# Residual-input DMA wait in the merge and routing block with a packed last token tile

A Trainium2 kernel in raw Bass, reviewed for correctness before it was run.

## The reference

~~~python
import math, functools
import jax, jax.numpy as jnp
from jax import lax
import numpy as np
D_MODEL = 1024
BATCH = 1
SEQ = 256
DEPTH = 1
DEC_BATCH = 8
DEC_SEQ = 8
PAST_LEN = 2048
PAGE_SIZE = 128
N_META = 16
HEAD_DIM = 64
A_WIDTH = D_MODEL // 2
A_HEADS = A_WIDTH // HEAD_DIM
B_WIDTH = D_MODEL // 2
B_HEADS = B_WIDTH // HEAD_DIM
W_LORA = 64
A_LORA = 64
G_LORA = 128
A_PROJ = 3 * A_WIDTH + W_LORA + A_LORA + G_LORA
B_PROJ = 3 * B_WIDTH + B_HEADS
P_TOTAL = A_PROJ + B_PROJ + 2 * D_MODEL
N_GROUPS = 4
EXP_PER_GROUP = 8
N_EXPERTS = N_GROUPS * EXP_PER_GROUP
TOP_K_IN_GROUP = 2
EXPERT_FF = D_MODEL // 4
Q_BLOCK = 128
RMS_EPS = 1e-6
GN_EPS = 64e-5
NEG_INF = -1e30
kernel_name = 'rwkv7_fox_gated_hier_moe_step'
def rms_norm(x, w):
    xf = x.astype(jnp.float32)
    y = xf * lax.rsqrt(jnp.mean(xf * xf, axis=-1, keepdims=True) + RMS_EPS)
    return (y * w.astype(jnp.float32)).astype(x.dtype)
def rwkv_scan(s0, r, w, k, v, kk, a):
    tm = lambda u: jnp.moveaxis(u.astype(jnp.float32), 1, 0)
    xs = (tm(r), tm(w), tm(k), tm(v), tm(kk), tm(kk * a))
    def step(s, inp):
        r_t, w_t, k_t, v_t, kk_t, b_t = inp
        sa = jnp.einsum('bhvk,bhk->bhv', s, kk_t)
        s = s * w_t[:, :, None, :] - sa[..., None] * b_t[:, :, None, :] + v_t[..., None] * k_t[:, :, None, :]
        return s, jnp.einsum('bhvk,bhk->bhv', s, r_t)
    s_fin, o = lax.scan(step, s0.astype(jnp.float32), xs)
    return s_fin, jnp.moveaxis(o, 0, 1)
def rwkv_branch(za, shift0, s0, p):
    b, t, _ = za.shape
    za_prev = jnp.concatenate([shift0[:, None, :].astype(za.dtype), za[:, :-1]], axis=1)
    zs = za + (za_prev - za) * p['mu']
    i1, i2, i3 = A_WIDTH, 2 * A_WIDTH, 3 * A_WIDTH
    i4 = i3 + W_LORA
    i5 = i4 + A_LORA
    r, k, v = zs[..., :i1], zs[..., i1:i2], zs[..., i2:i3]
    wl, al, gl = zs[..., i3:i4], zs[..., i4:i5], zs[..., i5:]
    log_w = -math.exp(-0.5) * jax.nn.sigmoid((p['w0'] + jnp.tanh(wl) @ p['w2']).astype(jnp.float32))
    a = jax.nn.sigmoid((p['a0'] + al @ p['a2']).astype(jnp.float32))
    g = (jax.nn.sigmoid(gl) @ p['g2']).astype(jnp.float32)
    heads = lambda u: u.astype(jnp.float32).reshape(b, t, A_HEADS, HEAD_DIM)
    kk = heads(k * p['k_k'])
    kk = kk * lax.rsqrt(jnp.maximum(jnp.sum(kk * kk, axis=-1, keepdims=True), 1e-24))
    k_mod = k.astype(jnp.float32) * (1.0 + (a - 1.0) * p['k_a'].astype(jnp.float32))
    rh, kh, vh, ah, wh = heads(r), heads(k_mod), heads(v), heads(a), jnp.exp(heads(log_w))
    s_fin, o = rwkv_scan(s0, rh, wh, kh, vh, kk, ah)
    mean = jnp.mean(o, axis=-1, keepdims=True)
    var = jnp.mean(jnp.square(o - mean), axis=-1, keepdims=True)
    o = (o - mean) * lax.rsqrt(var + GN_EPS)
    o = o * p['lnx_w'].astype(jnp.float32).reshape(A_HEADS, HEAD_DIM) + p['lnx_b'].astype(jnp.float32).reshape(A_HEADS, HEAD_DIM)
    bonus = jnp.sum(rh * kh * p['r_k'].astype(jnp.float32), axis=-1, keepdims=True) * vh
    out = ((o + bonus).reshape(b, t, A_WIDTH) * g).astype(za.dtype)
    return out, s_fin, za[:, -1]
def fox_features(zb, f_bias, q_norm, k_norm):
    b, t, _ = zb.shape
    heads = lambda u: u.reshape(b, t, B_HEADS, HEAD_DIM)
    q = rms_norm(heads(zb[..., :B_WIDTH]), q_norm)
    k = rms_norm(heads(zb[..., B_WIDTH:2 * B_WIDTH]), k_norm)
    v = heads(zb[..., 2 * B_WIDTH:3 * B_WIDTH])
    log_f = jax.nn.log_sigmoid((zb[..., 3 * B_WIDTH:] + f_bias).astype(jnp.float32))
    return q, k, v, log_f
def fox_attend(q, c_q, pos_q, k, v, c_k, pos_k):
    s = jnp.einsum('bqhd,bkhd->bhqk', q.astype(jnp.float32), k.astype(jnp.float32)) * (HEAD_DIM ** -0.5)
    s = s + jnp.swapaxes(c_q, 1, 2)[:, :, :, None] - jnp.swapaxes(c_k, 1, 2)[:, :, None, :]
    s = jnp.where(pos_k[None, :] <= pos_q[:, None], s, NEG_INF)
    pr = jax.nn.softmax(s, axis=-1)
    return jnp.einsum('bhqk,bkhd->bqhd', pr, v.astype(jnp.float32))
def fox_prompt(q, k, v, log_f):
    b, L = q.shape[0], q.shape[1]
    c = jnp.cumsum(log_f, axis=1)
    pos = jnp.arange(L)
    o_meta = fox_attend(q[:, :N_META], c[:, :N_META], pos[:N_META],
                        k[:, :N_META], v[:, :N_META], c[:, :N_META], pos[:N_META])
    n_blk = (L - N_META) // Q_BLOCK
    def one_block(i):
        start = N_META + i * Q_BLOCK
        qb = lax.dynamic_slice_in_dim(q, start, Q_BLOCK, axis=1)
        cb = lax.dynamic_slice_in_dim(c, start, Q_BLOCK, axis=1)
        return fox_attend(qb, cb, start + jnp.arange(Q_BLOCK), k, v, c, pos)
    o_blk = lax.map(one_block, jnp.arange(n_blk))
    o_real = jnp.moveaxis(o_blk, 0, 1).reshape(b, n_blk * Q_BLOCK, B_HEADS, HEAD_DIM)
    return jnp.concatenate([o_meta, o_real], axis=1)
def fox_sample(q, k, v, log_f, k_past, v_past, lf_past):
    past, t = k_past.shape[1], q.shape[1]
    lf_past = lf_past.astype(jnp.float32)
    r_past = lax.cumsum(lf_past, axis=1, reverse=True) - lf_past
    c_new = jnp.cumsum(log_f, axis=1)
    keys = jnp.concatenate([k_past, k.astype(k_past.dtype)], axis=1)
    vals = jnp.concatenate([v_past, v.astype(v_past.dtype)], axis=1)
    c_k = jnp.concatenate([-r_past, c_new], axis=1)
    return fox_attend(q, c_new, past + jnp.arange(t), keys, vals, c_k, jnp.arange(past + t))
def token_mixer(h, shift0, s0, attend, p):
    xn = rms_norm(h, p['ln1'])
    z = xn @ p['w_in']
    c1 = A_PROJ
    c2 = c1 + B_PROJ
    c3 = c2 + D_MODEL
    za, zb, ga, gb = z[..., :c1], z[..., c1:c2], z[..., c2:c3], z[..., c3:]
    oa, s_new, shift_new = rwkv_branch(za, shift0, s0, p)
    q, k, v, log_f = fox_features(zb, p['f_bias'], p['q_norm'], p['k_norm'])
    ob = attend(q, k, v, log_f)
    b, t, _ = h.shape
    ob = ob.reshape(b, t, B_WIDTH).astype(h.dtype)
    merged = jax.nn.sigmoid(ga) * (oa @ p['proj_a']) + jax.nn.sigmoid(gb) * (ob @ p['proj_b'])
    return (merged @ p['w_out']).astype(h.dtype), (k, v, log_f, s_new, shift_new)
def hier_moe(x, router_grp, router_exp, w1, w3, w2):
    shp = x.shape
    xt = x.reshape(-1, D_MODEL)
    n_tok = xt.shape[0]
    grp_prob = jax.nn.softmax((xt @ router_grp).astype(jnp.float32), axis=-1)
    gp, gi = lax.top_k(grp_prob, 1)
    exp_logits = (xt @ router_exp).astype(jnp.float32).reshape(n_tok, N_GROUPS, EXP_PER_GROUP)
    sel = jnp.take_along_axis(exp_logits, gi[:, :, None], axis=1)[:, 0]
    ev, ei = lax.top_k(sel, TOP_K_IN_GROUP)
    ew = jax.nn.softmax(ev, axis=-1) * gp
    eid = gi * EXP_PER_GROUP + ei
    combine = jnp.sum(jax.nn.one_hot(eid, N_EXPERTS, dtype=jnp.float32) * ew[..., None], axis=1)
    y = jnp.zeros((n_tok, D_MODEL), jnp.float32)
    for e in range(N_EXPERTS):
        hid = jax.nn.silu(xt @ w1[e]) * (xt @ w3[e])
        y = y + combine[:, e:e + 1] * (hid @ w2[e]).astype(jnp.float32)
    return y.astype(x.dtype).reshape(shp)
def setup_inputs(seed: int = 0) -> dict:
    key = jax.random.key(seed)
    keys = list(jax.random.split(key, 48))
    f32 = jnp.float32
    def nrm(shape, scale):
        return jax.random.normal(keys.pop(), shape, f32) * scale
    def gain(shape):
        return 1.0 + nrm(shape, 0.02)
    n_pages = PAST_LEN // PAGE_SIZE
    n_used = DEC_BATCH * n_pages
    n_phys = n_used + max(1, n_used // 4)
    f_center = jnp.linspace(1.0, 4.0, B_HEADS).astype(f32)
    inp = {}
    inp['x_prompt'] = nrm((BATCH, SEQ, D_MODEL), 1.0)
    inp['x_sample'] = nrm((DEC_BATCH, DEC_SEQ, D_MODEL), 1.0)
    inp['cache_k'] = nrm((DEPTH, n_phys, PAGE_SIZE, B_HEADS, HEAD_DIM), 1.0)
    inp['cache_v'] = nrm((DEPTH, n_phys, PAGE_SIZE, B_HEADS, HEAD_DIM), 1.0)
    inp['cache_logf'] = jax.nn.log_sigmoid(f_center + nrm((DEPTH, n_phys, PAGE_SIZE, B_HEADS), 1.0))
    inp['state_rwkv'] = nrm((DEPTH, DEC_BATCH, A_HEADS, HEAD_DIM, HEAD_DIM), 0.3)
    inp['state_shift'] = nrm((DEPTH, DEC_BATCH, A_PROJ), 1.0)
    inp['page_table'] = jax.random.permutation(keys.pop(), n_phys)[:n_used].reshape(DEC_BATCH, n_pages).astype(jnp.int32)
    inp['meta_tokens'] = nrm((N_META, D_MODEL), 1.0)
    inp['ln1_w'] = gain((DEPTH, D_MODEL))
    inp['w_in'] = nrm((DEPTH, D_MODEL, P_TOTAL), D_MODEL ** -0.5)
    inp['rwkv_mu'] = jax.random.uniform(keys.pop(), (DEPTH, A_PROJ), f32)
    inp['rwkv_w0'] = nrm((DEPTH, A_WIDTH), 0.5)
    inp['rwkv_w2'] = nrm((DEPTH, W_LORA, A_WIDTH), 0.5 * W_LORA ** -0.5)
    inp['rwkv_a0'] = nrm((DEPTH, A_WIDTH), 0.1)
    inp['rwkv_a2'] = nrm((DEPTH, A_LORA, A_WIDTH), 0.5 * A_LORA ** -0.5)
    inp['rwkv_g2'] = nrm((DEPTH, G_LORA, A_WIDTH), G_LORA ** -0.5)
    inp['rwkv_k_k'] = 0.85 + nrm((DEPTH, A_WIDTH), 0.05)
    inp['rwkv_k_a'] = 1.0 + nrm((DEPTH, A_WIDTH), 0.05)
    inp['rwkv_r_k'] = nrm((DEPTH, A_HEADS, HEAD_DIM), 0.1)
    inp['rwkv_lnx_w'] = gain((DEPTH, A_WIDTH))
    inp['rwkv_lnx_b'] = nrm((DEPTH, A_WIDTH), 0.02)
    inp['fox_q_norm'] = gain((DEPTH, HEAD_DIM))
    inp['fox_k_norm'] = gain((DEPTH, HEAD_DIM))
    inp['fox_f_bias'] = f_center + nrm((DEPTH, B_HEADS), 0.05)
    inp['proj_a'] = nrm((DEPTH, A_WIDTH, D_MODEL), A_WIDTH ** -0.5)
    inp['proj_b'] = nrm((DEPTH, B_WIDTH, D_MODEL), B_WIDTH ** -0.5)
    inp['w_out'] = nrm((DEPTH, D_MODEL, D_MODEL), D_MODEL ** -0.5)
    inp['ln2_w'] = gain((DEPTH, D_MODEL))
    inp['router_grp'] = nrm((DEPTH, D_MODEL, N_GROUPS), D_MODEL ** -0.5)
    inp['router_exp'] = nrm((DEPTH, D_MODEL, N_EXPERTS), D_MODEL ** -0.5)
    inp['exp_w1'] = nrm((DEPTH, N_EXPERTS, D_MODEL, EXPERT_FF), D_MODEL ** -0.5)
    inp['exp_w3'] = nrm((DEPTH, N_EXPERTS, D_MODEL, EXPERT_FF), D_MODEL ** -0.5)
    inp['exp_w2'] = nrm((DEPTH, N_EXPERTS, EXPERT_FF, D_MODEL), EXPERT_FF ** -0.5)
    inp['ln_f'] = gain((D_MODEL,))
    return inp
def reference(x_prompt, x_sample, cache_k, cache_v, cache_logf, state_rwkv, state_shift, page_table,
              meta_tokens, ln1_w, w_in, rwkv_mu, rwkv_w0, rwkv_w2, rwkv_a0, rwkv_a2, rwkv_g2,
              rwkv_k_k, rwkv_k_a, rwkv_r_k, rwkv_lnx_w, rwkv_lnx_b, fox_q_norm, fox_k_norm, fox_f_bias,
              proj_a, proj_b, w_out, ln2_w, router_grp, router_exp, exp_w1, exp_w3, exp_w2, ln_f):
    b_p = x_prompt.shape[0]
    b_s = x_sample.shape[0]
    n_pages = page_table.shape[1]
    past = n_pages * PAGE_SIZE
    meta = jnp.broadcast_to(meta_tokens[None].astype(x_prompt.dtype), (b_p, N_META, D_MODEL))
    hp = jnp.concatenate([meta, x_prompt], axis=1)
    hs = x_sample
    out_p = ([], [], [], [], [])
    out_s = ([], [], [], [], [])
    for l in range(DEPTH):
        p = {'ln1': ln1_w[l], 'w_in': w_in[l], 'mu': rwkv_mu[l], 'w0': rwkv_w0[l], 'w2': rwkv_w2[l],
             'a0': rwkv_a0[l], 'a2': rwkv_a2[l], 'g2': rwkv_g2[l], 'k_k': rwkv_k_k[l], 'k_a': rwkv_k_a[l],
             'r_k': rwkv_r_k[l], 'lnx_w': rwkv_lnx_w[l], 'lnx_b': rwkv_lnx_b[l], 'q_norm': fox_q_norm[l],
             'k_norm': fox_k_norm[l], 'f_bias': fox_f_bias[l], 'proj_a': proj_a[l], 'proj_b': proj_b[l],
             'w_out': w_out[l]}
        shift0 = jnp.zeros((b_p, A_PROJ), hp.dtype)
        s0 = jnp.zeros((b_p, A_HEADS, HEAD_DIM, HEAD_DIM), jnp.float32)
        mix_p, st_p = token_mixer(hp, shift0, s0, fox_prompt, p)
        hp = hp + mix_p
        k_past = cache_k[l][page_table].reshape(b_s, past, B_HEADS, HEAD_DIM)
        v_past = cache_v[l][page_table].reshape(b_s, past, B_HEADS, HEAD_DIM)
        lf_past = cache_logf[l][page_table].reshape(b_s, past, B_HEADS)
        attend_s = functools.partial(fox_sample, k_past=k_past, v_past=v_past, lf_past=lf_past)
        mix_s, st_s = token_mixer(hs, state_shift[l], state_rwkv[l], attend_s, p)
        hs = hs + mix_s
        for lst, arr in zip(out_p, st_p):
            lst.append(arr)
        for lst, arr in zip(out_s, st_s):
            lst.append(arr)
        if l == DEPTH - 1:
            hp = hp[:, N_META:]
        hp = hp + hier_moe(rms_norm(hp, ln2_w[l]), router_grp[l], router_exp[l], exp_w1[l], exp_w3[l], exp_w2[l])
        hs = hs + hier_moe(rms_norm(hs, ln2_w[l]), router_grp[l], router_exp[l], exp_w1[l], exp_w3[l], exp_w2[l])
    y_prompt = rms_norm(hp, ln_f)
    y_sample = rms_norm(hs, ln_f)
    k_p, v_p, lf_p, rw_p, sh_p = (jnp.stack(a, axis=0) for a in out_p)
    k_s, v_s, lf_s, rw_s, sh_s = (jnp.stack(a, axis=0) for a in out_s)
    return (y_prompt, y_sample, k_p, v_p, lf_p, rw_p, sh_p, k_s, v_s, lf_s, rw_s, sh_s)
_drawn_inputs = setup_inputs
def setup_inputs(seed=0):
    import zlib
    import numpy as np
    out = dict(_drawn_inputs(seed))
    spreads = {}
    factors = {'rwkv_k_k': 17.218,
     'rwkv_lnx_w': 8.0,
     'rwkv_lnx_b': 16.571,
     'fox_q_norm': 33.203,
     'ln_f': 7.503,
     'ln2_w': 4.8}
    for name, (base, spread) in spreads.items():
        noise = np.random.default_rng([zlib.crc32(name.encode()), seed]).standard_normal(out[name].shape)
        drawn = base * np.exp(spread * noise) if base else spread * noise
        out[name] = __import__('jax').numpy.asarray(drawn.astype(out[name].dtype))
    for name, factor in factors.items():
        out[name] = (out[name] * factor).astype(out[name].dtype)
    return out
~~~

## The kernel before

This version deadlocked:

~~~text
DeadlockException: Deadlock detected!
simulate(): machine quiescent with 52 timeline(s) still parked — deadlock:
  core 0 I-11134: parked on DeviceAcquire { device: Engine { engine: Activation, component: ISSUE_QUEUE }, role: OTHER, parts: DeviceParts { mask: 65535, mode: 0 } }
  core 0 I-8469: parked on SemWait { wait: SyncWait { sync_type: semaphore, id: 121, ant_name: Some("out_k"), wait_mode: sem_ge_imm, wait_value: Some(2), wait_reg: None }, receive_overhead_ns: 0 }
  core 0 I-8595: parked on DeviceAcquire { device: Engine { engine: PE, component: WAIT_STAGE }, role: OTHER, parts: DeviceParts { mask: 65535, mode: 0 } }
  core 0 I-8595: parked on SemWait { wait: SyncWait { sync_type: semaphore, id: 125, ant_name: Some("x2_ready"), wait_mode: sem_ge_imm, wait_value: Some(1), wait_reg: None }, receive_overhead_ns: 29 }
  core 0 I-8596: parked on DeviceAcquire { device: Engine { engine: PE, component: WAIT_STAGE }, role: OTHER, parts: DeviceParts { mask: 65535, mode: 0 } }
  core 0 I-8597: parked on DeviceAcquire { device: Engine { engine: PE, component: WAIT_STAGE }, role: OTHER, parts: DeviceParts { mask: 65535, mode: 0 } }
  core 0 I-8598: parked on DeviceAcquire { device: Engine { engine: PE, component: WAIT_STAGE }, role: OTHER, parts: DeviceParts { mask: 65535, mode: 0 } }
  core 0 I-8599: parked on DeviceAcquire { device: Engine { engine: PE, component: WAIT_STAGE }, role: OTHER, parts: DeviceParts { mask: 65535, mode: 0 } }
[cut]
~~~

Parts that the change does not touch are left out, as marked.

~~~python
import itertools
import math
import concourse.bass as bass
from concourse import mybir
from contextlib import ExitStack
DM, SEQ, NMETA, HD = 1024, 256, 16, 64
DB, DS = 8, 8
PAGE, NPAGES = 128, 16
AW = BW = DM // 2
NH = AW // HD
NPAIR = NH // 2
LORA, GL = 64, 128
AP_ = 3 * AW + 2 * LORA + GL
NG, EPG, FF = 4, 8, 256
NE = NG * EPG
LP = NMETA + SEQ
NS = DB * DS
T = LP + NS
P = 128
KT = DM // P
ROWS = [P, P, T - 2 * P]
NT = len(ROWS)
ATILES = AP_ // P
TM = T - NMETA
TROWS = [P, P, TM - 2 * P]
HALF = DM // 2
ZC = 1 + LP + DB * (1 + DS)
TW = NT * P
CH = 32
LAST = LP % CH
NCH = LP // CH + 1
DECAY = math.exp(-0.5)
RMS_EPS, GN_EPS, NEG = 1e-6, 64e-5, -1e30
SLOTS, SLOT = 8, 2048
CAP = 32
QE = P // CAP
NQD = NE // QE
MAXOV = 2 * (T - NMETA) // (CAP + 1)
# ... lines 39 to 41 left out
NPRM = ATILES + 28
# ... lines 43 to 68 left out
def build(nc, A, O):
    f32, i32 = mybir.dt.float32, mybir.dt.int32
    ALU, ACT, AX = mybir.AluOpType, mybir.ActivationFunctionType, mybir.AxisListType
# ... lines 72 to 74 left out
    def S(name):
        if name not in sems:
            sems[name] = nc.alloc_semaphore(name=name)
# ... lines 78 to 82 left out
    with ctx:
        NF = 53024
        arena = ctx.enter_context(nc.sbuf_tensor("arena", [P, NF], f32))
        pt_row = ctx.enter_context(nc.sbuf_tensor("pt_row", [1, DB * NPAGES], i32))
        pt_col = ctx.enter_context(nc.sbuf_tensor("pt_col", [P, 1], i32))
        bank = [ctx.enter_context(nc.psum_tensor(f"bank{i}", [P, 512], f32)) for i in range(8)]
# ... lines 89 to 148 left out
        UNITS = [(g, e) for g in range(NPAIR) for e in range(2)]
        NU = len(UNITS)
        vcol = lambda h: slice(2 * BW + h * HD, 2 * BW + (h + 1) * HD)
        PW = [P, P, NMETA]
# ... lines 153 to 165 left out
        gates_dram = nc.dram_tensor("gates_dram", (2 * (DM // P), P, TM), f32, kind="Internal").ap()
        NGT = 2 * (DM // P)
        GT_PRE, GT_LEVELS, GT_SAMPLES, GT_PAIRS = 6, 10, 12, 14
# ... lines 169 to 179 left out
        QUAD, FIRST = 3 * QE, len(wslot)
# ... lines 181 to 630 left out
        DIFF = {12: 0, 13: 1, 4: 2, 5: 3, 6: 4, 7: 5, 0: 6, 1: 7, 2: 8, 3: 9, 8: 10, 9: 11, 10: 12, 11: 13}
# ... lines 632 to 640 left out
        AL, BE, KA_, RH, VV = range(5)
# ... lines 642 to 868 left out
        SLOTS_OF = ((0, 2, 0), (0, 4, 2), (2, 4, 6))
        assert LP - 2 * P == LAST and NCH == 9
        with nc.Block("rwkv_pairs") as block:
# ... lines 872 to 926 left out
            def _(pe):
# ... lines 928 to 961 left out
                N_ = lambda g: lambda h, j, i: nn[strips[i], g, h, j, :]
                Q_ = lambda g, lo, hi: lambda h, j, i: qb[strips[i], g, h, j, lo:hi, :].rearrange("p a c -> p (a c)")
# ... lines 964 to 1185 left out
            def _(dve):
                ch = Chain(dve, S("w_dve"))
                TT, STT = nc.vector.tensor_tensor, nc.vector.scalar_tensor_tensor
# ... lines 1189 to 1298 left out
        NPOST = NGT - GT_PAIRS
# ... lines 1300 to 1459 left out
        gates_in = nc.alloc_semaphore(name="gates_in")
# ... lines 1461 to 1655 left out
        NHT = 2 * NT - 1
# ... lines 1657 to 1659 left out
        tga, tgb = (sp6(2, TM) for _ in range(2))
        mark_t = sp6.at
        xt6 = sp6(NHT, HALF)
        lnb2 = sp6(DM)
        lnb3 = sp6(HALF)
        pair, tri2 = sp6(P), sp6(P)
        UP, DN = slice(0, P // 2), slice(P // 2, P)
        mfills = [f + 16 for f in cache_fills]
        ND = DM // P
        sp7 = Space(arena, mark6, tail - SLOT)
        x2 = sp7(NHT, HALF)
        x2T = xnT[:, :, 0:TM]
        tile_of = lambda a, i: a[:, 2 * i:2 * i + 2, :].rearrange("p a n -> p (a n)") if i < NT - 1 else a[:, NHT - 1, :]
        E_ = NG + NE
        wr = q_all.rearrange("p b g c -> p (b g c)")[:, 0:KT * E_].rearrange("p (k e) -> p k e", k=KT)
        lg = sp7(NT, E_)
        desc = sp7(EPG)
        iot = sp7(P)
        one32 = sp7(NE)
        assert sp7.at <= mark_t
        mark7 = sp7.at
        sp7 = Space(arena, free_o - NPAIR * T, free_k)
        ohg, w4, eg = (sp7(NT, NG) for _ in range(3))
        el = sp7(NT, NG, EPG)
        sel, sel2, w8, oh1, oh2, cw = (sp7(NT, EPG) for _ in range(6))
        gm, gs, gp, m1, m2, wm, e12, wa, wb, dtmp = (sp7(NT) for _ in range(10))
        pick1, pick2, pick, wexp, posm, dov = (sp7(NT, NG, EPG) for _ in range(6))
        dest = sp7(2, NT)
        tot, novf, novt, pbi = (sp7(NE) for _ in range(4))
        gop = sp7(MAXOV)
        gcmp = sp7(MAXOV, NE)
        ss, ms, rt, rstd = (small[:, i * NT:(i + 1) * NT] for i in range(4))
        rt_x = small[:, 4 * NT:4 * NT + 1]
        jk = x2
        np_i = ctx.enter_context(nc.sbuf_tensor("np_i", [1, 1], i32))
        gop_i = ctx.enter_context(nc.sbuf_tensor("gop_i", [1, MAXOV], i32))
        with nc.Block("merge") as block:
            @block.sync
            def _(sp):
                for i in range(NT - 1):
                    sp.dma_start(tile_of(xt6, i), A["xp"][i * P:(i + 1) * P, :]).then_inc(S("xr_in"), 16)
                for r, c in ((UP, slice(0, HALF)), (DN, slice(HALF, DM))):
                    sp.dma_start(xt6[r, NHT - 1, :], A["xs"][:, c]).then_inc(S("xr_in"), 16)
                    sp.dma_start(lnb3[r, :], ln_row[1, c].partition_broadcast(P // 2)).then_inc(S("ln2_in"), 16)
                sp.dma_start(lnb2, ln_row[1, :].partition_broadcast(P)).then_inc(S("ln2_in"), 16)
                sp.dma_start(wr, A["w_r"]).then_inc(S("wr_in"), 16)
                expert_load(sp, 0, 2, QE - 1)
                for j in range(QE):
                    expert_load(sp, 1, 0, j)
                for j in range(QE):
                    sp.wait_ge(S("mg_ps"), 4 * j + 4)
                    expert_load(sp, 0, 0, j)
                sp.wait_ge(S("mg_ps"), 2 * ND)
                for j in range(QE - 1):
                    expert_load(sp, 0, 2, j)
                for j in range(QE):
                    if j < QE - 1:
                        sp.wait_ge(S("out_k"), 2 * j + 2)
                    else:
                        sp.wait_ge(S("ho_ps"), NHT)
                    expert_load(sp, 0, 1, j)
            @block.tensor
            def _(pe):
                for d in range(ND):
                    b0 = 2 * (d % 4)
                    n = d // 2
                    if d % 2 == 0:
                        pe.wait_ge(full[n], mfills[n])
                    if d >= 4:
                        pe.wait_ge(S("tg_sb"), 2 * (d - 4) + 2)
                    w = slot[n].rearrange("p (d a k n) -> p d a k n", d=2, a=2, k=4)
                    for a, src in enumerate((gate, obT)):
                        for k in range(4):
                            mm = nc.tensor.matmul(bank[b0 + a][:, 0:TM], w[:, d % 2, a, k, :], src[:, k, NMETA:T],
                                                  start=(k == 0), stop=(k == 3))
                        mm.then_inc(S("mg_ps"), 1)
                def out_proj(i, ks):
                    r = TROWS[i]
                    for k in ks:
                        n = 4 + k // 2
                        if i == 0:
                            if k % 2 == 0:
                                pe.wait_ge(full[n], mfills[n])
                            pe.wait_ge(S("m_ready"), ND if k == KT - 1 else ND - 1)
                        w = slot[n].rearrange("p (k n) -> p k n", k=2)
                        for half in range(2):
                            out = bank[2 * i + half][:, :] if i < NT - 1 else bank[4][(UP, DN)[half], :]
                            mm = nc.tensor.matmul(out, mT[:, k, i * P:i * P + r],
                                                  w[:, k % 2, half * HALF:(half + 1) * HALF],
                                                  start=(k == 0), stop=(k == KT - 1))
                            if k == KT - 1 and (half or i < NT - 1):
                                mm.then_inc(S("ho_ps"), 1)
                        if i == NT - 1 and k < KT - 1:
                            mm.then_inc(S("out_k"), 1)
                tbank, lbank = (6, 0, 2), (6, 0, 2)
                def turn_x2(i):
                    pe.wait_ge(S("x2_ready"), i + 1)
                    for half in range(2 if i < NT - 1 else 1):
                        for k in range(4):
                            mm = nc.tensor.transpose(bank[tbank[i] + half][:, k * P:(k + 1) * P],
                                                     x2[:, 2 * i + half, k * P:(k + 1) * P], ident)
                        mm.then_inc(S("x2T_ps"), 1)
                def pair_sums(name, b, col):
                    pe.wait_ge(S(name), NT)
                    nc.tensor.matmul(bank[b][:, col:col + 1], pair, ss[:, NT - 1:NT], start=True, stop=True)\
                        .then_inc(S("pair_ps"), 1)
                def logits(i):
                    n = TROWS[i]
                    if i == 0:
                        pe.wait_ge(S("wr_in"), 16)
                    pe.wait_ge(S("x2T_a"), i + 1)
                    pe.wait_ge(S("x2T_b"), i + 1)
                    for k in range(KT):
                        for r in (slice(0, P),) if i < NT - 1 else (UP, DN):
                            mm = nc.tensor.matmul(bank[lbank[i]][r, 0:E_], x2T[:, k, i * P:i * P + n], wr[:, k, :],
                                                  start=(k == 0), stop=(k == KT - 1))
                    mm.then_inc(S("lg_ps"), 1)
                out_proj(0, range(KT))
                out_proj(1, range(KT))
                turn_x2(0)
                out_proj(2, range(KT // 2))
                logits(0)
                turn_x2(1)
                out_proj(2, range(KT // 2, KT))
                pe.wait_ge(S("rconst"), 1)
                logits(1)
                pair_sums("ss2", 5, 0)
                turn_x2(2)
                logits(2)
                pe.wait_ge(S("pick_ready"), 1)
                fe = lambda i: pick[:, i].rearrange("p g e -> p (g e)")
                for i in range(NT):
                    for k in range(i + 1):
                        r = slice(0, TROWS[k])
                        nc.tensor.matmul(bank[7][:, i * NE:(i + 1) * NE],
                                         (ones if k < i else tri_tok if k < NT - 1 else tri2)[r, :], fe(k)[r, :],
                                         start=(k == 0), stop=(k == i))
                for k in range(NT):
                    r = slice(0, TROWS[k])
                    mm = nc.tensor.matmul(bank[7][:, NT * NE:(NT + 1) * NE], ones[r, :], fe(k)[r, :],
                                          start=(k == 0), stop=(k == NT - 1))
                mm.then_inc(S("cnt_ps"), 1)
            @block.scalar
            def _(act):
                act.wait_ge(gates_in, 16)
                for d in range(ND):
                    nc.scalar.activation(gsb[:, 2 * d:2 * d + 2, :], gsb[:, 2 * d:2 * d + 2, :], ACT.Sigmoid)\
                        .then_inc(S("sgm_sb"), 1)
                act.wait_ge(S("rz"), 1)
                nc.scalar.activation(rt_x, ones[:, 0:1], ACT.Sqrt)
                for i, n in enumerate(TROWS):
                    act.wait_ge(S("h2_sb"), min(2 * i + 2, NHT))
                    nc.scalar.activation(tile_of(jk, i), tile_of(h2, i), ACT.Square,
                                         accum_out=ss[:, i:i + 1]).then_inc(S("ss2"), 1)
                    act.wait_ge(S("ms2"), i + 1)
                    nc.scalar.activation(rt[:, i:i + 1], ms[:, i:i + 1], ACT.Sqrt).then_inc(S("rt2"), 1)
                    act.wait_ge(S("x2T_ps"), min(2 * i + 2, NHT))
                    src = bank[7 if i == 0 else 1] if i < NT - 1 else bank[2]
                    nc.scalar.activation(x2T[:, 4:8, i * P:i * P + n],
                                         src[:, :].rearrange("p (k t) -> p k t", k=4)[:, :, P - n:P],
                                         ACT.Copy).then_inc(S("x2T_b"), 1)
                act.wait_ge(S("eg_in"), 1)
                nc.scalar.activation(eg, eg, ACT.Exp).then_inc(S("eg_out"), 1)
                act.wait_ge(S("e12_in"), 1)
                nc.scalar.activation(e12, e12, ACT.Exp).then_inc(S("e12_out"), 1)
            @block.gpsimd
            def _(pool):
                for d in range(ND):
                    pool.wait_ge(S("tg_sb"), 2 * d + 2)
                    nc.gpsimd.tensor_tensor(mT[:, d, :], tga[:, d % 2, :], tgb[:, d % 2, :], add)\
                        .then_inc(S("m_ready"), 1)
                pool.wait_ge(S("m_ready"), ND)
                ch = Chain(pool, S("route_pool"))
                for i in range(8):
                    ch(nc.gpsimd.memset(desc[:, i:i + 1], float(EPG - i)))
                ch(nc.gpsimd.iota(iot, pattern=[[1, P]], base=0, channel_multiplier=0,
                                  allow_small_or_imprecise_dtypes=True))
                ch(nc.gpsimd.memset(one32, 1.0))
                for n in range(2):
                    h = slice(n * P // 2, (n + 1) * P // 2)
                    ch(nc.gpsimd.tensor_tensor(pair[:, h], ident[:, UP], ident[:, DN], add))
                    ch(nc.gpsimd.tensor_copy(tri2[:, h], tri_tok[:, UP]))
                pool.sem_inc(S("rconst"), 1)
            @block.vector
            def _(dve):
                for d in range(ND):
                    b0 = 2 * (d % 4)
                    if d >= 2:
                        dve.wait_ge(S("m_ready"), d - 1)
                    dve.wait_ge(S("sgm_sb"), d + 1)
                    for a, tgx in enumerate((tga, tgb)):
                        dve.wait_ge(S("mg_ps"), 2 * d + a + 1)
                        nc.vector.tensor_tensor(tgx[:, d % 2, :], bank[b0 + a][:, 0:TM], gsb[:, 2 * d + a, :], mult)\
                            .then_inc(S("tg_sb"), 1)
                ch = Chain(dve, S("route_dve"))
                TT, TS, STT, TR = (nc.vector.tensor_tensor, nc.vector.tensor_scalar, nc.vector.scalar_tensor_tensor,
                                   nc.vector.tensor_reduce)
                eq = ALU.is_equal
                ch(nc.vector.memset(ss, 1.0))
                dve.sem_inc(S("rz"), 1)
                dve.wait_ge(S("xr_in"), 80)
                def residual(i):
                    for n in range(2 * i, min(2 * i + 2, NHT)):
                        dve.wait_ge(S("ho_ps"), n + 1)
                        TT(h2[:, n, :], bank[n][:, :], xt6[:, n, :], add).then_inc(S("h2_sb"), 1)
                def norm(i):
                    if i < NT - 1:
                        dve.wait_ge(S("ss2"), i + 1)
                        sums = ss[:, i:i + 1]
                    else:
                        dve.wait_ge(S("pair_ps"), 1)
                        sums = bank[5][:, 0:1]
                    ch(TS(ms[:, i:i + 1], sums, 1.0 / DM, RMS_EPS, mult, add))
                    dve.sem_inc(S("ms2"), 1)
                    dve.wait_ge(S("rt2"), i + 1)
                    ch(nc.vector.reciprocal(rstd[:, i:i + 1], rt[:, i:i + 1]))
                    if i == 0:
                        dve.wait_ge(S("ln2_in"), 48)
                    STT(out=tile_of(x2, i), in0=tile_of(h2, i), scalar=rstd[:, i:i + 1],
                        in1=lnb2 if i < NT - 1 else lnb3, op0=mult, op1=mult).then_inc(S("x2_ready"), 1)
                def turned(i):
                    n = TROWS[i]
                    dve.wait_ge(S("x2T_ps"), 2 * i + 1)
                    nc.vector.tensor_copy(x2T[:, 0:4, i * P:i * P + n],
                                          bank[(6, 0, 2)[i]][:, :].rearrange("p (k t) -> p k t", k=4)[:, :, 0:n])\
                        .then_inc(S("x2T_a"), 1)
                def logits(i):
                    dve.wait_ge(S("lg_ps"), i + 1)
                    ch(nc.vector.tensor_copy(lg[:, i, :], bank[(6, 0, 2)[i]][:, 0:E_]))
                residual(0)
                norm(0)
                residual(1)
                turned(0)
                norm(1)
                logits(0)
                turned(1)
                residual(2)
                norm(2)
                logits(1)
                turned(2)
                logits(2)
                dve.wait_ge(S("rconst"), 1)
                def first(x, m, d, w, oh):
                    ch(TT(w, x, bc(m, 2, x.shape[2]), eq))
                    ch(TT(w, w, bc(d, 1, NT), mult))
                    ch(TR(wm, w, AX.X, vmax))
                    ch(TT(oh, w, bc(wm, 2, x.shape[2]), eq))
                g4 = lg[:, :, 0:NG]
                ch(TR(gm, g4, AX.X, vmax))
                ch(TT(eg, g4, bc(gm, 2, NG), sub))
                dve.sem_inc(S("eg_in"), 1)
                first(g4, gm, desc[:, EPG - NG:EPG], w4, ohg)
                ch(TT(el, lg[:, :, NG:].rearrange("p i (g e) -> p i g e", g=NG), bc(ohg, 3, EPG), mult))
                ch(TR(sel, el.rearrange("p i g e -> p i e g"), AX.X, add))
                ch(TR(m1, sel, AX.X, vmax))
                first(sel, m1, desc, w8, oh1)
                ch(STT(out=sel2, in0=oh1, scalar=NEG, in1=sel, op0=mult, op1=add))
                ch(TR(m2, sel2, AX.X, vmax))
                ch(TT(e12, m2, m1, sub))
                dve.sem_inc(S("e12_in"), 1)
                first(sel2, m2, desc, w8, oh2)
                ch(TT(pick1, bc(ohg, 3, EPG), bc(oh1, 2, NG), mult))
                ch(TT(pick2, bc(ohg, 3, EPG), bc(oh2, 2, NG), mult))
                ch(TT(pick, pick1, pick2, add))
                dve.sem_inc(S("pick_ready"), 1)
                dve.wait_ge(S("eg_out"), 1)
                ch(TR(gs, eg, AX.X, add))
                ch(nc.vector.reciprocal(gp, gs))
                dve.wait_ge(S("e12_out"), 1)
                ch(TS(wa, e12, 1.0, None, add))
                ch(nc.vector.reciprocal(wa, wa))
                ch(TT(wa, wa, gp, mult))
                ch(TT(wb, wa, e12, mult))
                ch(TT(cw, oh1, bc(wa, 2, EPG), mult))
                ch(TT(w8, oh2, bc(wb, 2, EPG), mult))
                ch(TT(cw, cw, w8, add))
                ch(TT(wexp, bc(ohg, 3, EPG), bc(cw, 2, NG), mult))
                dve.wait_ge(S("cnt_ps"), 1)
                ch(STT(out=posm, in0=bank[7][:, 0:NT * NE].rearrange("p (i g e) -> p i g e", i=NT, g=NG), scalar=1.0,
                       in1=pick, op0=add, op1=mult))
                ch(TS(posm, posm, -1.0, None, add))
                ch(nc.vector.tensor_copy(tot, bank[7][:, NT * NE:(NT + 1) * NE]))
        retire()
        gsel = Space(arena, mark7, mark_t + NHT * HALF)(NQD, NT, P)
        gselw = sp7(2, NT, P)
        otmp = sp7(NT, P)
        sp9 = Space(arena, mark_x, base)
        xg = sp9(2, KT, P)
        gT = sp9(NT, P)
        sig, hid = sp9(FF), sp9(FF)
        hT = sp9(2, P)
        yg = sp9(DM)
        osel, oselw = (sp9(NT, P) for _ in range(2))
        ohid = sp9(FF)
        ofull = full[12:15]
        ow = wslot[12:15]
        efills = [mfills[s] if s < SLOTS else 0 for s in range(len(wslot))]
        order = list(itertools.product(range(NQD), range(3), range(QE)))
        def filled(q, part, j):
            n = order.index((q, part, j))
            s = load_slot(q, part, j)
            return full[s], efills[s] + 16 * sum(load_slot(*order[m]) == s for m in range(n + 1))
        def freed(q, part, j):
            n = order.index((q, part, j))
            pq, pp_, _ = [order[m] for m in range(n) if load_slot(*order[m]) == load_slot(q, part, j)][-1]
            return (S(used[pp_]), pq + 1) if pp_ < 2 else (S("y_ps"), 2 * pq + 2)
        OVQ = 3
        used = ("w13a_used", "w13b_used")
        ybank = (0, 1, 2, 3, 6)
        with nc.Block("moe") as block:
            @block.sync
            def _(sp):
                for q, part, j in order[FIRST:]:
                    sp.wait_ge(*freed(q, part, j))
                    expert_load(sp, q, part, j)
                    if (q, part, j) == (OVQ, 2, QE - 1):
                        sp.wait_ge(S(used[0]), 2)
                        sp.wait_ge(S("ovt_ready"), 1)
                        n_pass = sp.value_load(np_i[0:1, 0:1], min_val=1, max_val=MAXOV)
                        with sp.Fori(0, n_pass) as p:
                            e = sp.value_load(gop_i[0:1, bass.ds(p, 1)], min_val=0, max_val=NE - 1)
                            sp.wait_ge(S("o_free"), p + 1)
                            for part in range(3):
                                sp.dma_start(ow[part], A["w_exp"][bass.ds(e, 1), part]
                                             .rearrange("a p n -> (a p) n")).then_inc(ofull[part], 16)
                sp.dma_start(lnb2, ln_row[2, :].partition_broadcast(P)).then_inc(S("lnf_in"), 16)
                for r, c in ((UP, slice(0, HALF)), (DN, slice(HALF, DM))):
                    sp.dma_start(lnb3[r, :], ln_row[2, c].partition_broadcast(P // 2)).then_inc(S("lnf_in"), 16)
                for i in range(NT - 1):
                    sp.wait_ge(S("y_ready"), i + 1)
                    sp.dma_start(O["y_p"][i * P:(i + 1) * P, :], tile_of(x2, i)).then_inc(S("y_out"), 16)
                sp.wait_ge(S("y_ready"), NT)
                for r, c in ((UP, slice(0, HALF)), (DN, slice(HALF, DM))):
                    sp.dma_start(O["y_s"][:, c], x2[r, NHT - 1, :]).then_inc(S("y_out"), 16)
                sp.wait_ge(S("y_out"), 64)
            @block.tensor
            def _(pe):
                pe.sem_inc(S("o_free"), 1)
                def gather(dst, lhs_sel, name):
                    for k in range(4):
                        for half, r in enumerate((UP, DN)):
                            nc.tensor.matmul(bank[half][:, k * P:(k + 1) * P], x2[r, NHT - 1, k * P:(k + 1) * P],
                                             lhs_sel[r, NT - 1, :], start=(k == 0), stop=False)
                    for half in range(2):
                        for k in range(4):
                            for i in range(NT - 1):
                                mm = nc.tensor.matmul(bank[half][:, k * P:(k + 1) * P],
                                                      x2[:, 2 * i + half, k * P:(k + 1) * P], lhs_sel[:, i, :],
                                                      start=False, stop=(k == 3 and i == NT - 2))
                        mm.then_inc(S(name), 1)
                def spread(n, dst):
                    i, half = divmod(n, 2)
                    if i < NT - 1:
                        return nc.tensor.matmul(dst[:, :], gT[:, i, :], yg[:, half * HALF:(half + 1) * HALF],
                                                start=True, stop=True)
                    for half, r in enumerate((UP, DN)):
                        mm = nc.tensor.matmul(dst[r, :], gT[:, i, r], yg[:, half * HALF:(half + 1) * HALF],
                                              start=True, stop=True)
                    return mm
                def gather_quad(q):
                    pe.wait_ge(S("gsel_ready"), q + 1)
                    if q:
                        pe.wait_ge(S("xg_sb"), 2 * q)
                    gather(xg[:, q % 2], gsel[:, q], "xg_ps")
                def hidden(q, part):
                    if part == 0:
                        pe.wait_ge(S("xg_sb"), 2 * q + 2)
                        if q:
                            pe.wait_ge(S("hid_ready"), q)
                    for k in range(4 * part, 4 * part + 4):
                        for j in range(QE):
                            s = load_slot(q, part, j)
                            if k % 4 == 0:
                                pe.wait_ge(*filled(q, part, j))
                            mm = nc.tensor.matmul(bank[2][j * CAP:(j + 1) * CAP, :],
                                                  xg[:, q % 2, k, j * CAP:(j + 1) * CAP],
                                                  wslot[s][:, (k % 4) * 512:(k % 4 + 1) * 512],
                                                  start=(k == 0), stop=(k == KT - 1))
                        if k % 4 == 3:
                            mm.then_inc(S(used[part]), 1)
                def scatter(q):
                    pe.wait_ge(S("gT_sb"), q + 1)
                    pe.wait_ge(S("yg_sb"), 2 * q + 2)
                    for n in range(NHT):
                        if n >= 2:
                            pe.wait_ge(S("hacc"), NHT * q + n - 1)
                        spread(n, bank[6 + n % 2]).then_inc(S("ys_ps"), 1)
                def outputs(q):
                    pe.wait_ge(S("hid_ready"), q + 1)
                    if q:
                        pe.wait_ge(S("hT_sb"), q)
                    for f in range(2):
                        mm = nc.tensor.transpose(bank[3][:, f * P:(f + 1) * P], hid[:, f * P:(f + 1) * P], ident)
                    mm.then_inc(S("hT_ps"), 1)
                    pe.wait_ge(S("hT_sb"), q + 1)
                    if q:
                        pe.wait_ge(S("yg_sb"), 2 * q)
                    for half in range(2):
                        for f in range(2):
                            for j in range(QE):
                                s = load_slot(q, 2, j)
# ... lines 2061 to 2183 left out
            def _(dve):
# ... lines 2185 to 2208 left out
                TT, TS, TR = nc.vector.tensor_tensor, nc.vector.tensor_scalar, nc.vector.tensor_reduce
# ... lines 2210 to 2300 left out
def kernel(**inputs):
# ... lines 2302 to 2344 left out
    for n, a in arrays.items():
        a = _np.ascontiguousarray(a)
        maps["in_" + n] = a
        A[n] = nc.dram_tensor("in_" + n, a.shape, _mybir.dt.from_np(a.dtype), kind="ExternalInput").ap()
    for n, s in outs.items():
        O[n] = nc.dram_tensor("out_" + n, s, _mybir.dt.float32, kind="ExternalOutput").ap()
    A["cn_dram"] = nc.dram_tensor("cn_dram", (NS, NH), _mybir.dt.float32, kind="Internal").ap()
# ... lines 2352 to 2361 left out
~~~

## The change

The merge block gates and projects the two mixer branches, adds the residual input and normalises. It then transposes the tokens for the router, and prefetches expert weights meanwhile. The 64 sample tokens are packed as one 128-partition half tile, with features 0–511 on the upper partitions and 512–1023 on the lower ones, so 320 tokens take five half tiles. The change sets the vector engine's wait for residual input to the completion count of the DMAs that load `xt6`.

~~~diff
--- before.py
+++ after.py
@@ -1856,9 +1856,9 @@
                                    nc.vector.tensor_reduce)
                 eq = ALU.is_equal
                 ch(nc.vector.memset(ss, 1.0))
                 dve.sem_inc(S("rz"), 1)
-                dve.wait_ge(S("xr_in"), 80)
+                dve.wait_ge(S("xr_in"), 64)
                 def residual(i):
                     for n in range(2 * i, min(2 * i + 2, NHT)):
                         dve.wait_ge(S("ho_ps"), n + 1)
                         TT(h2[:, n, :], bank[n][:, :], xt6[:, n, :], add).then_inc(S("h2_sb"), 1)
~~~

## The check

The check is the build for the chip, then a run in the instruction-level simulator with its race detector on. The run must end, and the outputs must be finite and agree with the reference within bounds. The ways it can end:

A. it passes
B. a data race: two accesses to the same memory (SBUF, PSUM or DRAM) that nothing orders, a PSUM bank conflict among them
C. a semaphore race: a wait that different increments can meet, or an increment or clear that is not ordered with a wait and can change what the wait sees
D. deadlock or hang: instructions wait on each other for ever, whether the build finds the cycle, the simulator stops, or the run times out
E. NaN or inf turns up in an output or on the way
F. wrong values: finite, but they differ from the reference by more than the check allows
G. a read of memory that was never written or still holds another tile's data, or an access out of bounds
H. the build refuses the kernel: no space, an operand or instruction that the hardware rules do not allow, or a check of the builder such as low-precision accumulation
I. the chip stops the program with an error

## The review, before the run

**The changed count.** `NT = 3`, so `for i in range(NT - 1)` issues two `xr_in` DMAs and the UP/DN loop issues two more. That makes 4 × 16 = 64. The `lnb3` loads in the same loop signal `ln2_in`, not `xr_in`. The old 80 equals 16 × `NHT`, which these four DMAs cannot reach. It explains the dump: PE parked on `x2_ready` ≥ 1 and SP on `out_k` ≥ 2, both downstream of DVE. 64 is the full total, so it covers all of `xt6` and no partial set of completions can satisfy it.

**Is there a second cycle behind it?**
- `ho_ps`: 2 + 2 + 1 = 5. `residual` waits for 1 to 5.
- `norm(0)`: `h2_sb` 2, `ss2` 1, `ms2` 1, `rt2` 1, `x2_ready` 1. This releases `turn_x2(0)`, and `x2T_ps` becomes 2.
- `logits(0)` on PE needs `x2T_a` and `x2T_b` at 1. DVE runs `turned(0)` before it waits on `lg_ps`.
- `norm(1)` releases `turn_x2(1)`, and `x2T_ps` becomes 4. PE then finishes `out_proj(2)`, which `residual(2)` needs.
- ACT's third Square waits for `min(6, 5) = 5` on `h2_sb`. `pair_sums` waits for `ss2` 3, `norm(2)` for `pair_ps` 1, `turn_x2(2)` for `x2_ready` 3. `x2T_ps` ends at 5, which both readers ask for.
- `out_k` reaches 7 and SP asks for 2, 4, 6, then `ho_ps` 5. `ln2_in` is 3 × 16 = 48.

No cycle is visible in this block.

**PSUM reuse.**
- Banks 0–5 are free for projection once `m_ready` ≥ 7. Banks 6 and 7 are free after `m_ready` = 8, which PE waits for at `k == KT-1` of tile 0.
- Transposes into banks 0/1 follow `x2_ready` 2, after `residual(0)`. Transposes into bank 2 follow `x2_ready` 3, after `residual(1)`.
- Router logits overwrite banks 6, 0 and 2 only after `x2T_a` and `x2T_b`.
- Bank 4 stays open across `logits(0)` and `turn_x2(1)`, which use other banks. Its two column tiles occupy different quadrants, so their `start` flags do not clear each other.

**Doubtful place: bank 2 for the packed tile.** DVE `turned(2)` and ACT's last copy both read bank 2 after `x2T_ps` = 5, and nothing orders them. Tiles 0 and 1 give each reader its own bank. The Trainium skill's "PSUM — Partial Sum Buffer" page says two engines reading one bank and quadrant at once also collide on silicon. Two reads are not an ordinary data race; the outcome depends on whether the checker models read-read collisions.

**SBUF reuse.**
- `jk = x2` is ACT scratch, and the DVE write of `x2` follows through `rt2`.
- `sp7` overlays `sp6` from `mark6`, behind `h2`. Pool writes `desc` and `iot` only after `pool.wait_ge(S("m_ready"), ND)`, when the gate reads and the `tga`/`tgb` reads are finished.
- `pair` and `tri2` sit beyond `mark_t`, and PE waits for `rconst` before using them.

**Packed layout and numerics.**
- `pair[p,q]` is 1 where p and q agree modulo 64, so both halves get the full row sum.
- `lnb3` carries the matching half of the weight on each partition half.
- The transposed tail gives columns 0:64 to `x2T[:, 0:4]` and 64:128 to `x2T[:, 4:8]`, as coded.
- Logits for the tail are written on both UP and DN, so no unwritten rows reach routing. Counts use only 64 rows, and `tri2` duplicates positions for the lower half.
- In `gather`, each bank has one `start` at `k == 0`; later columns find clear bits and overwrite.
- `spread` reassembles the two halves in separate quadrants. `y_out` is 4 × 16 = 64.

**Build.** The previous version reached simulation, and the change alters one immediate.

**Least trust.** Bank 2's two readers come first. After that come the expert-block engine bodies that are not shown: the deadlock stopped the previous version before any of them ran, so accumulator, `hacc` or final-norm mistakes could surface only now.

Chances: A 64%, B 15%, C 3%, D 6%, E 2%, F 6%, G 2%, H 1%, I 1%.

Forecast: A.

## The result

The version failed with a data race.

~~~text
PsumBankConflict: PSUM bank conflict (core 0): Activation READ(bank2) and the earlier DVE READ(bank2) both use PSUM bank 2, partitions 0-31, and nothing orders them: the earlier instruction is DVE instruction #484 and engine Activation is only synchronized with DVE instructions through #482. Two engines may not access one 2048-byte PSUM bank within the same 32-partition quadrant at the same time, reads included and whether or not their bytes overlap (here partitions 0-127 on DVE and 0-127 on Activation): the bank is one single-ported RAM per partition and the hardware does not arbitrate. On trn2 the NEFF runs to completion and NRT reports TRAINIUM_NC_ERROR_TYPE_PSUM_COLLISION (NRT_EXEC_COMPLETED_WITH_ERR, code 1004), a colliding read can return corrupted data and a colliding Activation or DVE write is mostly dropped; measured for every pairing of a PE write, an Activation read or write and a DVE read or write in one block, clean across quadrants and across banks. Order the two with a semaphore wait, or put them on different banks. (neuron-cc's scheduler fences such pairs, in a pass concourse does not run; Tile serializes the accesses to each PSUM bank.)
Prior Instruction I-8866 : DVE TensorCopy wait:S[x2T_ps]>=5 out=[dt.float32@arena_set+17806:[[53024, 128], [336, 4], [1, 64]]] in=[dt.float32@bank2_set:[[512, 128], [128, 4], [1, 64]]]  update:S[x2T_a]++1
Current Instruction I-8715 : ACT Activation wait:S[x2T_ps]>=5 out=[dt.float32@arena_set+19150:[[53024, 128], [336, 4], [1, 64]]] in=[dt.float32@bank2_set+64:[[512, 128], [128, 4], [1, 64]], 0, 1, 0] func=ActivationFunctionType.Copy  update:S[x2T_b]++1
Prior Instruction Traceback:
  File
~~~

## The repair

A later version passed the same check. Against the failing version:

~~~diff
--- before.py
+++ after.py
@@ -1663,18 +1663,24 @@
         lnb2 = sp6(DM)
         lnb3 = sp6(HALF)
         pair, tri2 = sp6(P), sp6(P)
         UP, DN = slice(0, P // 2), slice(P // 2, P)
         mfills = [f + 16 for f in cache_fills]
         ND = DM // P
         sp7 = Space(arena, mark6, tail - SLOT)
         x2 = sp7(NHT, HALF)
         x2T = xnT[:, :, 0:TM]
+        def turned_part(i, half, b):
+            if i < NT - 1:
+                return (x2T[:, 4 * half:4 * half + 4, i * P:(i + 1) * P],
+                        bank[b][:, :].rearrange("p (k t) -> p k t", k=4))
+            return (x2T[:, :, i * P:TM].rearrange("p (h k) t -> p k h t", h=2)[:, 2 * half:2 * half + 2],
+                    bank[b][:, 0:2 * P].rearrange("p (k h t) -> p k h t", k=2, h=2))
         tile_of = lambda a, i: a[:, 2 * i:2 * i + 2, :].rearrange("p a n -> p (a n)") if i < NT - 1 else a[:, NHT - 1, :]
         E_ = NG + NE
         wr = q_all.rearrange("p b g c -> p (b g c)")[:, 0:KT * E_].rearrange("p (k e) -> p k e", k=KT)
         lg = sp7(NT, E_)
         desc = sp7(EPG)
         iot = sp7(P)
         one32 = sp7(NE)
         assert sp7.at <= mark_t
         mark7 = sp7.at
@@ -1748,22 +1754,23 @@
                                                   w[:, k % 2, half * HALF:(half + 1) * HALF],
                                                   start=(k == 0), stop=(k == KT - 1))
                             if k == KT - 1 and (half or i < NT - 1):
                                 mm.then_inc(S("ho_ps"), 1)
                         if i == NT - 1 and k < KT - 1:
                             mm.then_inc(S("out_k"), 1)
                 tbank, lbank = (6, 0, 2), (6, 0, 2)
                 def turn_x2(i):
                     pe.wait_ge(S("x2_ready"), i + 1)
-                    for half in range(2 if i < NT - 1 else 1):
-                        for k in range(4):
+                    for half in range(2):
+                        for k in range(4 if i < NT - 1 else 2):
+                            n, c = (2 * i + half, k) if i < NT - 1 else (NHT - 1, 2 * half + k)
                             mm = nc.tensor.transpose(bank[tbank[i] + half][:, k * P:(k + 1) * P],
-                                                     x2[:, 2 * i + half, k * P:(k + 1) * P], ident)
+                                                     x2[:, n, c * P:(c + 1) * P], ident)
                         mm.then_inc(S("x2T_ps"), 1)
                 def pair_sums(name, b, col):
                     pe.wait_ge(S(name), NT)
                     nc.tensor.matmul(bank[b][:, col:col + 1], pair, ss[:, NT - 1:NT], start=True, stop=True)\
                         .then_inc(S("pair_ps"), 1)
                 def logits(i):
                     n = TROWS[i]
                     if i == 0:
                         pe.wait_ge(S("wr_in"), 16)
@@ -1801,29 +1808,26 @@
                 mm.then_inc(S("cnt_ps"), 1)
             @block.scalar
             def _(act):
                 act.wait_ge(gates_in, 16)
                 for d in range(ND):
                     nc.scalar.activation(gsb[:, 2 * d:2 * d + 2, :], gsb[:, 2 * d:2 * d + 2, :], ACT.Sigmoid)\
                         .then_inc(S("sgm_sb"), 1)
                 act.wait_ge(S("rz"), 1)
                 nc.scalar.activation(rt_x, ones[:, 0:1], ACT.Sqrt)
-                for i, n in enumerate(TROWS):
+                for i in range(NT):
                     act.wait_ge(S("h2_sb"), min(2 * i + 2, NHT))
                     nc.scalar.activation(tile_of(jk, i), tile_of(h2, i), ACT.Square,
                                          accum_out=ss[:, i:i + 1]).then_inc(S("ss2"), 1)
                     act.wait_ge(S("ms2"), i + 1)
                     nc.scalar.activation(rt[:, i:i + 1], ms[:, i:i + 1], ACT.Sqrt).then_inc(S("rt2"), 1)
-                    act.wait_ge(S("x2T_ps"), min(2 * i + 2, NHT))
-                    src = bank[7 if i == 0 else 1] if i < NT - 1 else bank[2]
-                    nc.scalar.activation(x2T[:, 4:8, i * P:i * P + n],
-                                         src[:, :].rearrange("p (k t) -> p k t", k=4)[:, :, P - n:P],
-                                         ACT.Copy).then_inc(S("x2T_b"), 1)
+                    act.wait_ge(S("x2T_ps"), 2 * i + 2)
+                    nc.scalar.activation(*turned_part(i, 1, (6, 0, 2)[i] + 1), ACT.Copy).then_inc(S("x2T_b"), 1)
                 act.wait_ge(S("eg_in"), 1)
                 nc.scalar.activation(eg, eg, ACT.Exp).then_inc(S("eg_out"), 1)
                 act.wait_ge(S("e12_in"), 1)
                 nc.scalar.activation(e12, e12, ACT.Exp).then_inc(S("e12_out"), 1)
             @block.gpsimd
             def _(pool):
                 for d in range(ND):
                     pool.wait_ge(S("tg_sb"), 2 * d + 2)
                     nc.gpsimd.tensor_tensor(mT[:, d, :], tga[:, d % 2, :], tgb[:, d % 2, :], add)\
@@ -1872,23 +1876,20 @@
                     ch(TS(ms[:, i:i + 1], sums, 1.0 / DM, RMS_EPS, mult, add))
                     dve.sem_inc(S("ms2"), 1)
                     dve.wait_ge(S("rt2"), i + 1)
                     ch(nc.vector.reciprocal(rstd[:, i:i + 1], rt[:, i:i + 1]))
                     if i == 0:
                         dve.wait_ge(S("ln2_in"), 48)
                     STT(out=tile_of(x2, i), in0=tile_of(h2, i), scalar=rstd[:, i:i + 1],
                         in1=lnb2 if i < NT - 1 else lnb3, op0=mult, op1=mult).then_inc(S("x2_ready"), 1)
                 def turned(i):
-                    n = TROWS[i]
                     dve.wait_ge(S("x2T_ps"), 2 * i + 1)
-                    nc.vector.tensor_copy(x2T[:, 0:4, i * P:i * P + n],
-                                          bank[(6, 0, 2)[i]][:, :].rearrange("p (k t) -> p k t", k=4)[:, :, 0:n])\
-                        .then_inc(S("x2T_a"), 1)
+                    nc.vector.tensor_copy(*turned_part(i, 0, (6, 0, 2)[i])).then_inc(S("x2T_a"), 1)
                 def logits(i):
                     dve.wait_ge(S("lg_ps"), i + 1)
                     ch(nc.vector.tensor_copy(lg[:, i, :], bank[(6, 0, 2)[i]][:, 0:E_]))
                 residual(0)
                 norm(0)
                 residual(1)
                 turned(0)
                 norm(1)
                 logits(0)
~~~

## Which parts matter

Each of these was run through the same check:

- only the part of the repair at lines 1672 to 1672 (from `tile_of = lambda a, i: a[:, 2 * i:2 * i + 2, :].rearrange("p a n -> p `) of the failing version: failed with a data race, as before
- only the part of the repair at lines 1757 to 1760 (from `for half in range(2 if i < NT - 1 else 1):`) of the failing version: failed with a data race, as before
- the repair without its part at lines 1757 to 1760 (from `for half in range(2 if i < NT - 1 else 1):`) of the failing version: deadlocked ("DeadlockException: Deadlock detected! / simulate(): machine quiescent with 45 timeline(s) still parked — deadlock: /   core 0 I-11134: parked on DeviceAcquire { device: Engine { engine: Activation, component: WAIT_STAGE }, role: OTHER, parts: DeviceParts { mask: 65535, mode: 0 } }")
- the repair without its part at lines 1810 to 1810 (from `for i, n in enumerate(TROWS):`) of the failing version: passed the check
- the repair without its part at lines 1881 to 1885 (from `n = TROWS[i]`) of the failing version: failed with a data race ("RaceCondition: Single-core race (core 0) / WRITE(arena) without proper synchronization with prior op WRITE(arena) which is DVE instruction #484, but this WRITE is only synchronized with DVE instructions through #482. / Prior Instruction I-8866 : DVE TensorCopy wait:S[x2T_ps]>=5 out=[dt.float32@arena_set+17806:[[53024, 128], [336, 4], [1, 64]]] in=[dt.float32@bank2_set:[[512, 128], [128, 4], [1, 64]]]  update:S[x2T_a]++1")

## Why

The fault is two readers of one PSUM bank, released by the same count, with nothing ordering one against the other.

**How the last tile comes to share a bank.** `turn_x2` uses `tbank = (6, 0, 2)` and loops `for half in range(2 if i < NT - 1 else 1)`. Tiles 0 and 1 fill two banks each, 6/7 and 0/1. The packed tile 2 fills only bank 2. `x2T_ps` therefore ends at 2 + 2 + 1 = 5.

Both engines evacuate that bank:
- DVE in `turned(2)` waits for `2 * i + 1` = 5. It reads columns 0:64 of each 128-column group of bank 2.
- ACT on its third trip waits for `min(2 * i + 2, NHT)` = 5. Its source is `bank[7 if i == 0 else 1] if i < NT - 1 else bank[2]`, columns 64:128 of each group.

Both printed instructions show `wait:S[x2T_ps]>=5`, and their inputs start at `bank2_set` and `bank2_set+64`. The wait orders each copy after the transposes, not after the other copy. The bytes read do not overlap, but the rule goes by bank and quadrant.

**What "through #482" fits.** PE starts tile 2's transposes after `x2_ready` 3, which the last `STT` in `norm(2)` increments. Through PE, ACT is therefore ordered after that `STT`. Two DVE engine instructions follow it: the copy in `logits(1)`, then the copy in `turned(2)`. That fits #482, #483 and #484 if only engine instructions are numbered, which the message does not state.

**The changed line is not the cause.** Four DMAs of 16 make 64, and the passing version keeps that wait. The old count of 80 stopped DVE before it reached this place, so the conflict was already in the code and simply out of reach.

**The repair.** It splits tile 2 by feature block. PE transposes blocks 0 and 1 into bank 2 and blocks 2 and 3 into bank 3, with one increment after each pair, so `x2T_ps` reaches 6. DVE still waits for 5 and reads bank 2. ACT waits for 6 and reads bank 3. `turned_part` gives DVE rows 0, 1, 4, 5 of `x2T` and ACT rows 2, 3, 6, 7, so the outputs are disjoint too. Bank 3 is free by then, because `residual(1)` read it before `x2_ready` 3. This is a cure: the shared bank is gone, and the result passes the check.

**What the runs of parts decide.**
- The hunk that adds `turned_part`, alone: same race. It only adds a definition.
- The PE loop alone: same race. Both readers still wait for 5 and still read bank 2.
- The repair without the PE loop: deadlock. In PE order `turn_x2(2)` gives the fifth and last `x2T_ps` increment, and `logits(2)` then waits for `x2T_b` 3. ACT waits for `x2T_ps` 6 before the copy that would give that `x2T_b`. The printed line names only ACT's wait stage; the count supplies the rest.
- The repair without the DVE hunk: a write race on the arena. DVE writes rows 0–3 while ACT writes 2, 3, 6, 7, so rows 2 and 3 collide.
- The repair without the loop header `for i, n in enumerate(TROWS):`: passes. That line has no part in it.

The ACT copy hunk was not removed on its own (not run). By the code it is needed, since it moves ACT off bank 2.

**Not settled.** It is not shown what values the failing version would have produced. Ordering ACT's copy behind DVE's with a wait on `x2T_a` at `NT` would by the code order the two reads, and no cycle is visible from it (not run).

## On a chip

The hazard exists on a chip as well. The Trainium skill's "PSUM — Partial Sum Buffer" page reports that a ScalarE read overlapping a VectorE read of one bank and quadrant, even at disjoint columns, raised the collision error on every measured execute, with each engine issuing 16 back-to-back accesses, and that colliding readers mostly get wrong data. Here one count releases both copies, so overlap is likely, and by the code corrupted `x2T` columns would feed the router logits of the sample tokens.

## The review in hindsight

The review named the cause and chose another letter. It wrote that `turned(2)` and ACT's last copy "both read bank 2 after `x2T_ps` = 5, and nothing orders them", called this the place of least trust, gave B 15% and forecast A.

The step that went wrong is "Two reads are not an ordinary data race; the outcome depends on whether the checker models read-read collisions." The review had already cited the page that counts reads against reads as a collision. With no ordering found and a documented hardware error, the suspicion was open, and case B includes a PSUM bank conflict. It assumed leniency in the checker without any line to support it.

The code also offered a contrast. Tiles 0 and 1 use 6/7 and 0/1, one bank per reader, and the review noted this. The exception for tile 2, `else bank[2]` against `(6, 0, 2)[i]`, was the one place that broke the pattern.

Its counts were sound: `xr_in` at 64 is the full total, and no deadlock came before the conflict.

## What to carry to other kernels

When a tile shrinks so that two evacuating engines share what used to be two PSUM banks, list the readers of each bank and look for a wait between them. Waiting on the same producer count orders each reader after the producer and not after the other, and disjoint columns do not help. When a change removes a deadlock, review the code behind the old stopping point as code that has not yet run. When work is divided anew between two engines, change the producer's counts, both readers' banks and both output ranges together: here one missing piece gave a deadlock and another a write race.
